# A change to a kernel

A Trainium2 kernel in raw Bass. Each change is traced through the code before it is run; then its result is given, and at the end why.

## The inputs

From the reference program:

~~~python
D_MODEL = 1024
BATCH = 1
SEQ = 256
DEPTH = 2
N_A_LAYERS = DEPTH // 2
N_B_LAYERS = DEPTH - N_A_LAYERS
D_FF = 2816
CONV_WIDTH = 3
N_HEADS = 16
N_KV_GROUPS = 4
HEADS_PER_GROUP = N_HEADS // N_KV_GROUPS
HEAD_DIM = D_MODEL // N_HEADS
N_BRANCH = 3
CMP_BLOCK = 32
CMP_STRIDE = 16
CMP_HIDDEN = 2 * HEAD_DIM
SLC_BLOCK = 64
N_SELECT = 16
WINDOW = 512
Q_BLOCK = 128
N_BUCKETS = 32
MAX_EXACT = N_BUCKETS // 2
MAX_DISTANCE = 4096
EPS = 1e-6
NEG = -1e30
BIG = 1e30
QBLK = 128
NORM_EPS = 1e-6
ROPE_BASE = 10000.0
MAX_POS_OFFSET = 4096
A_HEADS = 8
A_HEAD_DIM = 64
IDX_HEADS = 4
IDX_DIM = 64
DSA_TOPK = 256
A_WIDTH = A_HEADS * A_HEAD_DIM
B_HEADS = 4
B_QK_DIM = 64
B_V_DIM = 128
RET_CHUNK = 128
B_WIDTH = B_HEADS * B_V_DIM
C_HEADS = 4
C_QK_DIM = 64
C_V_DIM = 128
C_WIDTH = C_HEADS * C_V_DIM
D_HEADS = 8
D_NOPE_DIM = 64
D_ROPE_DIM = 32
D_V_DIM = 64
D_Q_LORA = 256
D_KV_LORA = 128
D_WIDTH = D_HEADS * D_V_DIM
EVEN_MIX_WIDTH = A_WIDTH + B_WIDTH
EVEN_IN = sum(EVEN_WIDTHS)
def setup_inputs(seed=0):
    out = dict(first_inputs(seed))
    for name, value in second_inputs(seed + 1).items():
        if name != "x":
            out[name + "_2"] = value
    return out
def setup_inputs(seed=0):
    import zlib
    import numpy as np
    out = dict(_drawn_inputs(seed))
    spreads = {}
    factors = {'ffn2_norm': 3.116,
     'attn_q_norm': 7.746,
     'kv_norm': 5.181,
     'k_norm': 7.448,
     'cmp_pe_k': 4.583,
     'post_norm_2': 3.446,
     'diff_subln_2': 6.727,
     'mla_q_norm_2': 8.0,
     'mla_kv_norm_2': 8.0}
    for name, (base, spread) in spreads.items():
        noise = np.random.default_rng([zlib.crc32(name.encode()), seed]).standard_normal(out[name].shape)
        drawn = base * np.exp(spread * noise) if base else spread * noise
        out[name] = __import__('jax').numpy.asarray(drawn.astype(out[name].dtype))
    for name, factor in factors.items():
        out[name] = (out[name] * factor).astype(out[name].dtype)
    return out
~~~

## The kernel

This version passes the check below. Parts that the changes do not touch are left out, as marked.

~~~python
from contextlib import ExitStack
import numpy as np
import concourse.bass as bass
from concourse import mybir
F32 = mybir.dt.float32
F32R = mybir.dt.float32r
BF16 = mybir.dt.bfloat16
I32 = mybir.dt.int32
ALU = mybir.AluOpType
ACT = mybir.ActivationFunctionType
AX = mybir.AxisListType.X
P = 128
T = 256
# ... lines 14 to 18 left out
ND = 4
# ... lines 20 to 31 left out
C_ID, C_ONE, C_BLK, C_PB, C_PD, C_M, C_DEC, C_FRB, C_FRD, C_PM = (
# ... lines 33 to 68 left out
        row = 32
# ... lines 70 to 74 left out
class Tiles:
    def __init__(self, base, starts):
        self.base, self.starts = base, starts
    def __getitem__(self, key):
        rows, t, cols = key
        return self.base[rows, self.starts[t]:self.starts[t] + T][:, cols]
def build(nc, a, out):
    ctx = ExitStack()
    with ctx:
        def sb(name, shape, dt=F32):
            return ctx.enter_context(nc.sbuf_tensor(name, shape, dt))
        sems = {}
        def S(name):
            if name not in sems:
                sems[name] = ctx.enter_context(nc.semaphore(name))
            return sems[name]
# ... lines 91 to 95 left out
        sqs = sb("sqs", [P, 512])
# ... lines 97 to 106 left out
        gsub, gmq, gmk, gq, gk = par[:, 112:113], par[:, 113:115], par[:, 115:116], par[:, 116:117], par[:, 117:120]
# ... lines 108 to 118 left out
        rt = sb("rt", [P, 512])
        rstd = sb("rstd", [P, 512])
# ... lines 121 to 141 left out
        psum = ctx.enter_context(nc.psum_tensor("psum", [P, 8 * 512], F32))
        bank = [psum[:, 512 * i:512 * (i + 1)] for i in range(8)]
# ... lines 144 to 151 left out
        ident = cst[:, C_ID:C_ID + P]
        blk1 = cst[:, C_BLK:C_BLK + P]
# ... lines 154 to 161 left out
        qT = arena[:, 20:28]
# ... lines 163 to 263 left out
        row = 0
# ... lines 265 to 426 left out
        JOBS = {
            "kv": [fm(0, raw[:, 0:2]), fm(1, raw[:, 2:4]), fm(2, kT[:, 0:2]), nat(3, 0, T, vn[:, 0]),
                   fm(4, kT[:, 2:4]), nat(5, 0, T, vn[:, 1])],
            "q": [fm(0, qT[:, 0:2]), nat(1, 0, 48, gates[:, :, :], ACT.Sigmoid)]
            + [fm(c + 1, qT[:, 2 * c:2 * c + 2]) for c in range(1, 4)],
            "even": [fm(c, bqk[:, 2 * c:2 * c + 2]) for c in range(2)]
            + [fm(2, iq)]
            + [special(3, [("F", 0, lambda w: w[:, 0:P], P), ("F", T, lambda w: w[:, 64:132], 68)],
                       [(ik[64:P], lambda b: b[64:P, 0:T], slice(64, P)),
                        (ik[0:64], lambda b: b[0:64, T:2 * T], slice(0, 64)),
                        (iwT, lambda b: b[64:68, T:2 * T], slice(64, 68))])]
# ... lines 438 to 444 left out
            + [special(1, [("F", 0, lambda w: w[:, 0:P], P)], [(dq[:, 2], lambda b: b[:, 0:T], slice(0, P))])]
            + [special(1, [("F", 0, lambda w: w[:, 64:160], 96)],
                       [(dkr[64:96, :], lambda b: b[64:96, 0:T], slice(64, 96))])]
# ... lines 448 to 465 left out
        def nsa_duos():
            duos = []
            for pair in range(8):
                g, heads = pair // 2, (2 * pair, 2 * pair + 1)
                rows = [slice(0, 64), slice(64, P)]
                q = [qT[r, pair] for r in rows]
                gate = [gates[:, :, 6 * pair + br:6 * pair + br + 4:3].rearrange("p t h -> p h t") for br in range(3)]
                tile = dict(tile=pair, unit=pair, gate=None)
                duos.append(dict(kind="cmp", q=q, k=[kcT[r, g * NC:(g + 1) * NC] for r in rows],
                                 bias=tcmp[:, :].rearrange("p (i n h) -> p h i n", i=2, h=16)[:, 2 * pair:2 * pair + 2],
                                 scale=SQRT_D, v=[vc[:, g * 64:(g + 1) * 64]] * 2, rows=rows, coef=gate[0],
                                 first=True, last=False, **tile))
                for br in range(2):
                    src = [kT if (g % 2) == half else kS for half in range(2)]
                    duos.append(dict(kind="full", q=q, k=[src[i][rows[i], 2 * br + g // 2] for i in range(2)],
                                     bias=t384[:, pair % 2, :, :], scale=SQRT_D,
                                     v=[[vn[:, br, t, g * 64:(g + 1) * 64] for t in range(2)]] * 2, rows=rows,
                                     coef=gate[1 + br], first=False, last=br == 1, **tile))
            return duos
        def even_duos():
            duos = []
            rows = [slice(0, 64), slice(64, P)]
            for pair in range(4):
                duos.append(dict(kind="full", q=[eq[r, pair] for r in rows], k=[ek[r, pair] for r in rows],
                                 bias=dmask[:, None, :].to_broadcast([P, 2, 384]), scale=SQRT_D,
                                 v=[[ev[:, t, h * 64:(h + 1) * 64] for t in range(2)] for h in (2 * pair, 2 * pair + 1)],
                                 rows=rows, coef=None, first=True, last=True, tile=pair, unit=pair, gate=eg[:, pair]))
            return duos
        def odd_duos():
            duos = []
            bias = causal[:, None, :].to_broadcast([P, 2, 384])
            rows = [slice(0, 64), slice(64, P)]
            for h in range(4):
                v = [cv[:, t, h * P:(h + 1) * P] for t in range(2)]
                duos.append(dict(kind="full", q=[cq[r, h] for r in rows], k=[ck[r, h] for r in rows], bias=bias,
                                 scale=SQRT_D, v=[v, v], rows=[slice(0, P)] * 2, coef="lambda", first=True, last=True,
                                 tile=h, unit=h, gate=None))
            for pair in range(4):
                hs = (2 * pair, 2 * pair + 1)
                duos.append(dict(kind="full", q=[q96[0:96, h] for h in hs], k=[k96[0:96, h] for h in hs], bias=bias,
                                 scale=96 ** -0.5, v=[[mv[:, t, h * 64:(h + 1) * 64] for t in range(2)] for h in hs],
                                 rows=rows, coef=None, first=True, last=True, tile=4 + pair, unit=4 + pair,
                                 gate=dg[:, pair]))
            return duos
        STAGES = {"nsa": nsa_duos(), "even": even_duos(), "odd": odd_duos()}
        DBASE, FBASE, UBASE = {}, {}, {}
        m0 = f0 = u0 = 0
        for name, duos in STAGES.items():
            DBASE[name], FBASE[name], UBASE[name] = m0, f0, u0
# ... lines 515 to 519 left out
        TILE_COUNT = {"nsa": {c: c + 1 for c in range(8)}, "even": {0: 9, 1: 10, 2: 11, 3: 12, 4: 13, 5: 13, 6: 14, 7: 14},
                      "odd": {4: 15, 5: 16, 6: 17, 7: 18, 0: 19, 1: 19, 2: 20, 3: 20}}
        @block.tensor
        def _(pe):
            wb = Ring("b")
            n = dict(half=0, rn=0, sq=0, sqn=0, pj=0, ffn=0, hid=0, sa=0, tok=0, copy=0, res=RES)
            mm = nc.tensor.matmul
            pe.sem_inc(wb.free, 2)
            def sum_squares(nacc, w, mat, src=None, dst=None):
                src = sqs[:, :] if src is None else src
                dst = bank[6] if dst is None else dst
                n["sq"] += 1
                pe.wait_ge(S("sq_ready"), n["sq"])
                if dst is bank[6]:
                    pe.wait_ge(S("rt_ready"), n["rn"])
                for t in range(nacc):
# ... lines 536 to 541 stand in the diff
                for j in range(4):
                    n["half"] += 1
                    pe.wait_ge(S("half_ready"), n["half"])
                    m = mm(bank[6][:, 0:T], one1, sqm[:, 2 * j, :], start=j == 0, stop=j == 3)
                m.then_inc(S("ss_ready"), 1)
                n["rn"] += 1
                n["sqn"] += 4
            def sum_pairs():
                pe.wait_ge(S("rt_ready"), n["rn"])
                for j in range(4):
                    pe.wait_ge(S("sqn_ready"), n["sqn"] + j + 1)
                    for t in (2 * j, 2 * j + 1):
                        m = mm(bank[7][:, T:2 * T], one1, sqm[:, t, :], start=t == 0, stop=t == KT - 1)
                m.then_inc(S("ss_ready"), 1)
                n["rn"] += 1
                n["sqn"] += 4
            def turn_rms():
                n["tok"] += 1
                pe.wait_ge(S("rms_ready"), n["tok"])
                for tt in range(2):
                    m = mm(bank[7][:, T - 2 + tt:T - 1 + tt], rln[:, tt * P:(tt + 1) * P], ident[:, 0:1],
                           start=True, stop=True)
                m.then_inc(S("tok_ready"), 1)
            def first_chunk(dsts, cols):
                for k in range(KT):
                    pe.wait_ge(S("gh_ready"), n["hn"] + k + 1)
                    for i, (dst, c) in enumerate(zip(dsts, cols)):
                        wh, wl = c(k)
                        mm(dst, wh, hnh[:, k, :], start=k == 0 and i == 0, stop=False)
                        mm(dst, wl, hnh[:, k, :], start=False, stop=False)
                for k in range(KT):
                    pe.wait_ge(S("hn_ready"), n["hn"] + k + 1)
                    for i, (dst, c) in enumerate(zip(dsts, cols)):
                        m = mm(dst, c(k)[0], hnl[:, k, :], start=False, stop=k == KT - 1 and i == len(dsts) - 1)
                n["hn"] += KT
                return m
            def mm3(dst, wh, wl, xh, xl, start, stop):
                mm(dst, wh, xh, start=start, stop=False)
                mm(dst, wh, xl, start=False, stop=False)
                return mm(dst, wl, xh, start=False, stop=stop)
            def add_rows(i, u, xh, xl, chunks, tiles=None, first=False):
# ... lines 583 to 586 left out
                for o in range(KT):
                    c = slice(o * P, (o + 1) * P)
# ... lines 589 to 593 left out
            def weights(s, g):
                c = slice(g * P, (g + 1) * P)
# ... lines 596 to 602 left out
            def ffn(sums=True, extra=lambda: None, halves=False):
                def up(i, u):
# ... lines 605 to 614 left out
                    for g in range(2):
                        c = slice(g * P, (g + 1) * P)
# ... lines 617 to 640 left out
            def conv():
                def gates_in(i, u):
# ... lines 643 to 650 left out
                    for g, dst in enumerate((bank[b][:, 0:T], bank[b][:, T:2 * T], bank[b + 1][:, 0:T])):
                        if i is FIRST and u == 0 and g < 2:
                            continue
                        if g == 2 and u == 1:
                            pe.wait_ge(S("rt_ready"), n["rn"])
                        if g != 1:
                            pe.wait_ge(S("a_lo"), n["sa"] + 2 * u + g // 2 + 1 + 4 * i)
                        s, c = (n["sa"] + g // 2) % 2, slice(g % 2 * P, g % 2 * P + P)
# ... lines 659 to 675 left out
            def project(name, between=lambda chunk: None):
                jobs = JOBS[name]
                for idx, job in enumerate(jobs):
# ... lines 679 to 695 left out
                    else:
                        for kind, at, cols, m_ in job["parts"]:
                            for k in range(KT):
# ... lines 699 to 702 left out
                                else:
                                    t = slice(m_ * P, (m_ + 1) * P)
# ... lines 705 to 708 left out
                    if idx == 1:
                        turn_rms()
                    if idx == len(jobs) - 1 or jobs[idx + 1]["chunk"] != chunk:
                        between(chunk)
                n["sa"] += len(COLS[name])
            def mix_out(name):
                pe.wait_ge(S("rt_ready"), n["rn"])
                for i, c in enumerate(OUT_ORDER[name]):
                    if c in TILE_COUNT[name]:
                        pe.wait_ge(S("tile_ready"), TILE_COUNT[name][c])
                    add_rows(i // 2, i % 2, hnh[:, c, :], hnl[:, c, :], KT,
                             (row_tile(wbh, wah, i), row_tile(wbl, wal, i)), i == 0)
                n["res"] += RES
                wb.advance(KT)
            def attend(name, between=lambda st: None):
                duos = STAGES[name]
                M, d0, u0_ = len(duos), DBASE[name], UBASE[name]
                for st in range(M + LAG + 1):
                    between(st)
                    if st < M:
                        g, du = d0 + st, duos[st]
                        x0 = 2 * (g % 2)
                        q, k = du["q"], du["k"]
                        if g >= 2:
                            pe.wait_ge(S("max_ready"), g - 1)
                        if du["kind"] == "full":
                            for i in range(2):
                                mm(bank[x0 + i][:, 0:T], q[i][:, P:T], k[i], start=True, stop=True)
                            for i in range(2):
                                x = mm(bank[x0 + i][:, T:384], q[i][:, 0:P], k[i][:, 0:P], start=True, stop=True)
                        else:
                            for t in range(2):
                                for i in range(2):
                                    x = mm(bank[x0 + i][:, t * NC:(t + 1) * NC], q[i][:, t * P:(t + 1) * P], k[i],
                                           start=True, stop=True)
                        x.then_inc(S("s_ready"), 1)
                    if st >= LAG and st - LAG < M:
                        j = st - LAG
                        g, du = d0 + j, duos[j]
# ... lines 748 to 753 left out
                        for i in range(1 if merged else 2):
                            p, b = probs(g)[:, i], bank[6 + i]
                            if du["kind"] == "full":
                                pe.transpose(b[:, 0:P], p[:, T:384], ident)
                                pe.transpose(b[:, P:T], p[:, 0:P], ident)
                                x = pe.transpose(b[:, T:384], p[:, P:T], ident)
                            else:
                                pe.transpose(b[0:NC, 0:P], p[:, 0:NC], ident)
                                x = pe.transpose(b[0:NC, P:T], p[:, NC:2 * NC], ident)
                        x.then_inc(S("pt_ready"), 1)
                    if st >= LAG + 1:
# ... lines 765 to 772 left out
                        rows = du["rows"]
                        if du["kind"] == "cmp":
                            for i in range(2):
                                x = mm(o[rows[i], 0:T], v_[i], pt[i][0:NC, 0:T], start=first, stop=last)
                        elif du["coef"] == "lambda":
                            mm(o[:, 0:T], v_[0][0], pt[0][:, 0:T], start=True, stop=False)
                            x = mm(o[:, P:T], v_[0][1], pt[0][:, T:384], start=False, stop=True)
                        else:
                            for i in range(2):
                                mm(o[rows[i], 0:T], v_[i][0], pt[i][:, 0:T], start=first, stop=False)
                            for i in range(2):
                                x = mm(o[rows[i], P:T], v_[i][1], pt[i][:, T:384], start=False, stop=last)
# ... lines 785 to 789 left out
            for j in range(4):
                for t in range(2):
                    for tt in range(2):
                        x = pe.transpose(bank[j][:, t * T + tt * P:t * T + (tt + 1) * P],
                                         xn[:, tt, (2 * j + t) * P:(2 * j + t + 1) * P], ident)
# ... lines 795 to 797 left out
            mm(bank[7][0:16, 0:EW], rb[:, :], onehot[:, 0:EW], start=True, stop=True).then_inc(S("rows_ready"), 1)
            mm(bank[5][0:16, 0:EW], rb[:, :], onehot[:, EW:2 * EW], start=True, stop=True).then_inc(S("rows_ready"), 1)
# ... lines 800 to 818 left out
            def kv_between(c):
                if c in (3, 5):
                    sum_squares(1, 512, blk1)
            project("kv", kv_between)
            pe.wait_ge(S("cmp_w_loaded"), 32)
            for v in range(2):
                pe.wait_ge(S("blk_ready"), 8 * (v + 1))
                if v == 1:
                    pe.wait_ge(S("rt_ready"), n["rn"])
                for j in range(16):
                    x = mm(bank[7 - v][:, 0:60], w1s[v][:, j, :], blk[:, v, j, :], start=j == 0, stop=j == 15)
                x.then_inc(S("cmp_ready"), 1)
            ffn(sums=False)
            pe.wait_ge(S("hcmp_ready"), 2)
            def q_between(c):
                if c == 0:
                    mm(bank[0][:, 0:60], w2k[:, :], hcmp[:, 0, :], start=True, stop=True)
                    for g in range(4):
# ... lines 837 to 842 stand in the diff
            pe.wait_ge(S("nsa_in"), 1)
# ... lines 844 to 854 stand in the diff
            def index_scores(heads):
                for h in heads:
                    r = slice(64 * (h % 2), 64 * (h % 2) + 64)
                    if h >= 2:
                        pe.wait_ge(S("relu_ready"), h - 1)
                    for tt in range(2):
                        x = mm(bank[h % 2][:, tt * T:(tt + 1) * T], iq[r, h // 2, tt * P:(tt + 1) * P], ik[r, :],
                               start=True, stop=True)
                    x.then_inc(S("idx_ready"), 1)
            def retention_scores(heads):
                for h in heads:
                    r = slice(64 * (h % 2), 64 * (h % 2) + 64)
                    q, k = rot[r, h // 2], rot[r, 2 + h // 2]
# ... lines 868 to 870 left out
                    mm(b[:, 0:T], k[:, 0:P], q, start=True, stop=True)
                    mm(b[:, T:384], k[:, P:T], q[:, P:T], start=True, stop=True).then_inc(S("ret_s"), 1)
            def retention_values(heads):
                for h in heads:
# ... lines 875 to 879 left out
                    mm(o[:, 0:T], bv[:, 0, h * P:(h + 1) * P], p[:, 0:T], start=True, stop=False)
                    mm(o[:, P:T], bv[:, 1, h * P:(h + 1) * P], p[:, T:384], start=False, stop=True
                       ).then_inc(S("ret_o"), 1)
            def even_between(c):
                if c == 2:
                    wait_scaled(pe, PJ["q"] + 2)
                    for j in range(2):
                        x = mm(bank[2 + j][:, :], cst[:, C_PB:C_PB + P],
                               bqk[:, 2 * j:2 * j + 2, :], start=True, stop=True)
                    x.then_inc(S("bswap_ready"), 1)
                elif c == 4:
                    wait_scaled(pe, PJ["q"] + 4)
                    pe.wait_ge(S("rt_ready"), n["rn"])
# ... lines 893 to 902 left out
                elif c == 7:
                    wait_finished(pe, PJ["q"] + 6)
                    pe.wait_ge(S("rt_ready"), n["rn"])
# ... lines 906 to 909 left out
                elif c == 10:
                    pe.wait_ge(S("ret_out"), 4)
                    for j in range(2):
                        x = mm(bank[2 + j][:, :], one1, bqk[:, 2 * j:2 * j + 2, :], start=True, stop=True)
                    x.then_inc(S("gn_sum"), 1)
                elif c in (12, 13):
                    sum_squares(1, 512, one1)
# ... lines 917 to 920 left out
            attend("even")
            mix_out("even")
            sum_residual()
            def odd_between(c):
                if c == 2:
                    sum_squares(2, T, one1)
                elif c == 3:
                    sum_squares(1, T, one1)
                elif c == 4:
                    wait_scaled(pe, PJ["even"] + 3)
                    mm(bank[7][64:96, 0:T], cst[64:96, C_PD + 64:C_PD + 96], dkr[64:96, :], start=True, stop=True
                       ).then_inc(S("dkr_swap"), 1)
                elif c == 5:
                    pe.wait_ge(S("latent_w_loaded"), 32)
                    pe.wait_ge(S("lat_ready"), 1)
                    for h in range(8):
                        for k in range(2):
                            x = mm(bank[h // 2][0:96, h % 2 * T:(h % 2 + 1) * T], uq[:, k, h * 96:(h + 1) * 96],
# ... lines 939 to 941 left out
                elif c == 6:
                    pe.wait_ge(S("rt_ready"), n["rn"])
                    pe.wait_ge(S("dkr_turned"), 1)
                    vcols = ukv.rearrange("p (h c) -> p h c", h=8)[:, :, 64:P]
                    for tt in range(2):
                        x = mm(bank[6 + tt][:, :], dq[:, 2, tt * P:(tt + 1) * P], vcols, start=True, stop=True)
                    x.then_inc(S("mv_mm"), 1)
                elif c == 7:
                    for h in range(8):
                        if h % 2 == 0:
                            pe.wait_ge(S("q96_evac"), h // 2 + 1)
                        x = mm(bank[h // 2][0:64, h % 2 * T:(h % 2 + 1) * T], ukv[:, h * P:h * P + 64],
# ... lines 954 to 956 left out
                elif c == 8:
                    for j in range(4):
                        pe.wait_ge(S("k96_evac"), j + 1)
                        mm(bank[j][0:96, :], cst[0:96, C_PD:C_PD + 96], q96[0:96, 2 * j:2 * j + 2, :],
# ... lines 961 to 963 left out
            def sum_heads(st):
                if st in (9, 10):
                    pe.wait_ge(S("max_ready"), DBASE["odd"] + 7)
# ... lines 967 to 970 left out
            for j in range(4):
                half, tt = j // 2, j % 2
                if Y_BANK[j] == 6:
                    pe.wait_ge(S("rt_ready"), n["rn"])
# ... lines 975 to 987 left out
        def _(act):
# ... lines 989 to 1029 left out
            def squares(srcs, dst=None):
                dst = sqs[:, :] if dst is None else dst
                at = 0
                act.wait_ge(S("ss_ready"), n["rn"])
# ... lines 1034 to 1036 left out
                x.then_inc(S("sq_ready"), 1)
            def take_root(w, inv, dst=None, used=0, src=None):
                dst = rt if dst is None else dst
                src = bank[6] if src is None else src
                act.wait_ge(S("ss_ready"), n["rn"] + 1)
                act.wait_ge(S("rt_used"), n["rn"] - used)
                act.activation(dst[:, 0:w], src[:, 0:w], ACT.Sqrt, bias=eps[:, 0:1], scale=inv
                               ).then_inc(S("rt_ready"), 1)
                n["rn"] += 1
# ... lines 1046 to 1049 left out
            def root_residual(src, wait):
                act.wait_ge(S("ss_ready"), n["rn"])
# ... lines 1052 to 1055 left out
                act.wait_ge(S("ss_ready"), n["rn"] + 1)
                act.wait_ge(S("rt_used"), n["rn"])
                act.activation(rt[:, 0:T], bank[6][:, 0:T], ACT.Sqrt, bias=eps[:, 0:1], scale=1.0 / D
                               ).then_inc(S("rt_ready"), 1)
# ... lines 1060 to 1073 left out
            def deferred_norm(g):
                act.wait_ge(S("ss_ready"), n["rn"])
# ... lines 1076 to 1084 left out
            def root_pairs():
                act.wait_ge(S("ss_ready"), n["rn"] + 1)
                act.wait_ge(S("rt_used"), n["rn"])
                act.activation(rt[:, 0:T], bank[7][:, T:2 * T], ACT.Sqrt, bias=eps[:, 0:1], scale=1.0 / D
                               ).then_inc(S("rt_ready"), 1)
# ... lines 1090 to 1157 left out
            def project(name, between=lambda chunk: None):
                jobs = JOBS[name]
                n["pn"] += 1
                for idx, job in enumerate(jobs):
# ... lines 1162 to 1164 left out
                    if idx == 1:
                        act.wait_ge(S("tok_ready"), n["pn"])
                        link(act.activation(rtok, bank[7][:, T - 2:T], ACT.Copy))
                        act.sem_inc(S("tok_copied"), 1)
# ... lines 1169 to 1195 left out
            def attend(name, behind=lambda st: None):
                duos = STAGES[name]
                M, d0 = len(duos), DBASE[name]
                for st in range(M + LAG + 2):
                    if LAG <= st < M + LAG:
                        g = d0 + st - LAG
                        act.wait_ge(S("pt_ready"), g + 1)
                        if g >= 2:
                            act.wait_ge(S("pv_done"), g - 1)
                        r = slice(2 * (g % 2), 2 * (g % 2) + 2)
                        if duos[st - LAG]["coef"] == "lambda":
                            x = act.activation(ptb[:, 2 * (g % 2), :], bank[6][:, 0:384], ACT.Copy)
                        elif duos[st - LAG]["kind"] == "full":
                            x = act.activation(ptb[:, r, :], two_banks(6, P, 384), ACT.Copy)
                        else:
                            x = act.activation(ptb[0:NC, r, 0:T], two_banks(6, NC, T), ACT.Copy)
                        x.then_inc(S("pt_copied"), 1)
                    if name == "nsa" and st >= LAG + 2 and duos[st - LAG - 2]["last"]:
                        du = duos[st - LAG - 2]
                        act.wait_ge(S("pv_done"), d0 + st - LAG - 1)
                        act.activation(hnh[:, du["tile"], :], bank[4 + du["unit"] % 2][:, 0:T], ACT.Copy
                                       ).then_inc(S("o_hi"), 1)
                    if st < M:
                        g = d0 + st
                        act.wait_ge(S("max_ready"), g + 1)
                        if duos[st]["kind"] == "cmp":
                            p = probs(g)[:, :, 0:2 * NC]
                            x = act.activation(p, p, ACT.Exp)
                        else:
                            for m in range(2):
                                r, p = 2 * (g % ND) + m, probs(g)[:, m]
                                for lo, hi, i in ((0, T, 1), (T, 384, 0)):
                                    x = act.activation(p[:, lo:hi], p[:, lo:hi], ACT.Exp, scale=-1.0,
                                                       bias=nmx[:, r, i:i + 1], accum_out=sm[:, r, i:i + 1])
                        x.then_inc(S("exp_ready"), 1)
                    behind(st)
# ... lines 1232 to 1238 left out
            for half in range(2):
                k = slice(4 * half, 4 * half + 4)
# ... lines 1241 to 1250 left out
            act.sem_inc(S("a_hi"), 1)
# ... lines 1252 to 1255 left out
            act.dma_start(posi[:, :], a["positions_2"].to_broadcast([P, T])).then_inc(S("rest_loaded"), 16)
# ... lines 1257 to 1271 left out
            def kv_between(c):
# ... lines 1273 to 1275 left out
                elif c in (3, 5):
                    take_root(512, 1.0 / 64)
            project("kv", kv_between)
            first_two("ffn")
            act.wait_ge(S("pj_ready"), n["pj"])
            for t in range(KT):
                gained(G_FFN1_1, t)
            for v in range(2):
                act.wait_ge(S("cmp_ready"), v + 1)
                act.activation(hcmp[:, v, :], bank[7 - v][:, 0:60], ACT.Gelu_apprx_tanh).then_inc(S("hcmp_ready"), 1)
            ffn(G_FFN1_1, "q", sums=False)
            deferred_norm(G_MIX_1)
            def q_between(c):
                if c == 0:
                    act.wait_ge(S("kc_ready"), 1)
                    act.activation(vc[:, :], bank[1][0:NC, 0:T], ACT.Copy)
# ... lines 1292 to 1302 stand in the diff
            ffn(G_FFN2_1, "even")
            deferred_norm(G_PRE_0)
            def even_between(c):
                if c == 4:
                    act.wait_ge(S("widx_turned"), 1)
                    act.activation(widx[:, :, :].rearrange("p t h -> p (t h)"), bank[6][:, 0:8], ACT.Copy
                                   ).then_inc(S("widx_ready"), 1)
                if c in (4, 6):
                    for h in (c - 4, c - 3):
                        act.wait_ge(S("idx_ready"), h + 1)
                        if h >= 2:
                            act.wait_ge(S("score_done"), h - 1)
# ... lines 1315 to 1320 left out
                if c in (12, 13):
                    take_root(512, 1.0 / P, (rt, sqs)[c - 12], c - 12)
# ... lines 1323 to 1329 left out
            attend("even")
# ... lines 1331 to 1334 left out
            def odd_between(c):
# ... lines 1336 to 1338 left out
                elif c == 2:
                    take_root(T, 1.0 / 256)
                    squares([(dq[:, 2, :], T)])
                elif c == 3:
                    take_root(T, 1.0 / 128)
# ... lines 1344 to 1362 left out
            def c_norm(st):
                if st in (7, 9):
                    j = (st - 7) // 2
                    act.wait_ge(S("c_out"), j + 1)
                    squares([(cq[:, 2 * j:2 * j + 2, :].rearrange("p t c -> p (t c)"), 512)], (sqs[:, :], rstd[:, :])[j])
                elif st in (10, 11):
                    take_root(512, 1.0 / P, (rt, sqs)[st - 10], st - 10, bank[st - 10])
            attend("odd", c_norm)
# ... lines 1371 to 1378 left out
        def _(v):
            link = Link(v, "dve_link")
            n = dict(rn=0, ffn=0, hid=0, acc=0, sa=0, ra=0, gh=0, sqn=0, pj=0, copy=0)
            v.sem_inc(S("a_free"), 2)
            v.sem_inc(S("hid_ready"), 2)
            v.sem_inc(S("gs_ready"), 2)
            v.sem_inc(S("conv_ready"), 2)
            def inverse_root(w):
                v.wait_ge(S("rt_ready"), n["rn"] + 1)
                link(v.reciprocal(rstd[:, 0:w], rt[:, 0:w]))
                v.sem_inc(S("rt_used"), 1)
                n["rn"] += 1
            def inverse_rms(tokens=False):
                v.wait_ge(S("rt_ready"), n["rn"] + 1)
                link(v.reciprocal(rln, rt[:, 0:T]))
                v.sem_inc(S("rt_used"), 1)
                if tokens:
                    v.sem_inc(S("rms_ready"), 1)
                n["rn"] += 1
            def lo_a(w=T, i=0, u=0):
# ... lines 1399 to 1403 left out
                v.sem_inc(S("a_free"), 1)
# ... lines 1405 to 1446 left out
            def residual(scale, g=None):
# ... lines 1448 to 1454 left out
                v.sem_inc(wb_free, 1)
# ... lines 1456 to 1458 left out
            def post_residual(g, following=None, last=False):
# ... lines 1460 to 1466 left out
                v.sem_inc(wb_free, 1)
# ... lines 1468 to 1485 left out
            def ffn(g, after, sums=True, tasks={}):
# ... lines 1487 to 1489 left out
                def step(i, u, more=True):
                    hs, gs = (n["hid"] + u) % 2, (n["ffn"] + u) % 2
                    v.wait_ge(S("gu_ready"), n["ffn"] + u + 1 + 2 * i)
                    v.tensor_tensor(tmp[:, gs, :].rearrange("p (g c) -> p g c", g=2),
                                    bank[4 + gs][:, :].rearrange("p (g c) -> p g c", g=2),
                                    rln[:, None, :].to_broadcast([P, 2, T]), ALU.mult).then_inc(S("gs_ready"), 1)
# ... lines 1496 to 1526 left out
            def conv(after):
                r2 = rstd[:, 0:T]
                link(v.memset(tmp[:, 0, 0:2], 0.0))
                def first_lows(half):
# ... lines 1531 to 1534 left out
                    if half:
                        x.then_inc(S("a_lo"), 1)
                        v.wait_ge(S("a_lo"), n["sa"] + 1)
                        v.sem_inc(S("a_free"), 1)
# ... lines 1539 to 1563 left out
                def lo_conv(i, u, j):
# ... lines 1565 to 1570 left out
                    v.sem_inc(S("a_free"), 1)
# ... lines 1572 to 1588 left out
            def attend(name, between=lambda st: None, behind=lambda st: None):
# ... lines 1590 to 1592 left out
                for st in range(M + back):
                    between(st)
                    if st < M:
                        g, du = d0 + st, duos[st]
                        x0, r = 2 * (g % 2), slice(2 * (g % ND), 2 * (g % ND) + 2)
                        v.wait_ge(S("s_ready"), g + 1)
# ... lines 1599 to 1618 left out
                    if 1 <= st <= M:
# ... lines 1620 to 1626 left out
                        if du["coef"] is None:
                            v.reciprocal(rs[:, r, :], sm[:, r, :]).then_inc(S("rs_ready"), 1)
# ... lines 1629 to 1652 left out
                    if st >= back and duos[st - back]["last"]:
# ... lines 1654 to 1668 left out
                        if name == "nsa":
                            v.wait_ge(S("o_evac"), u0_ + du["unit"] + 1)
                            v.sem_inc(S("tile_ready"), 1)
# ... lines 1672 to 1674 left out
                        elif tile % 2:
                            v.wait_ge(S("o_evac"), u0_ + du["unit"] + 1)
                            v.sem_inc(S("c_out"), 1)
# ... lines 1678 to 1693 left out
            for half in range(2):
# ... lines 1695 to 1699 left out
                k = slice(4 * half, 4 * half + 4)
# ... lines 1701 to 1704 left out
            v.sem_inc(S("a_lo"), 1)
            v.sem_inc(S("a_free"), 1)
            n["sqn"] += 4
            lo_first("ffn", 1)
            def copy_parameters():
# ... lines 1710 to 1712 left out
                v.sem_inc(S("par_ready"), 1)
            def reduce_angle(ang, col):
# ... lines 1715 to 1722 left out
                v.sem_inc(S("ang_ready"), 1)
# ... lines 1724 to 1741 left out
            def kv_between(c):
                if c in (3, 5):
# ... lines 1744 to 1746 left out
                    link(v.scalar_tensor_tensor(kk, kk, gk[:, 1 + r:2 + r], rstd[:, :], ALU.mult, ALU.mult))
            project("kv", kv_between)
            v.sem_inc(S("kT_ready"), 1)
# ... lines 1750 to 1753 left out
            lo_first("q", 1)
            def normed_queries(j):
                inverse_root(512)
                qq = qT[:, 2 * j:2 * j + 2, :].rearrange("p t c -> p (t c)")
                link(v.scalar_tensor_tensor(qq, qq, gq[:, 0:1], rstd[:, :], ALU.mult, ALU.mult))
            def q_between(c):
                if c == 1:
                    inverse_root(60)
                    link(v.scalar_tensor_tensor(kcT[:, :], kcT[:, :], gk[:, 0:1], rstd[:, 0:60], ALU.mult, ALU.mult))
                elif c in (2, 3):
                    normed_queries(c - 2)
# ... lines 1765 to 1782 stand in the diff
            attend("nsa", late_queries)
            mix_rest("nsa")
            lo_first("ffn", 0)
            residual(1.0, G_FFN2_1)
            lo_first("ffn", 1)
            ffn(G_FFN2_1, "even")
            residual(0.5, G_PRE_0)
            lo_first("even", 1)
            def rotate(i):
                link(v.tensor_tensor(rot[:, i, :], bank[2 + i // 2][:, i % 2 * T:(i % 2 + 1) * T], rope[:, 1, :],
                                     ALU.mult))
                link(v.tensor_tensor(tmp[:, 0, 0:T], bqk[:, i, :], rope[:, 0, :], ALU.mult))
                return link(v.tensor_tensor(rot[:, i, :], rot[:, i, :], tmp[:, 0, 0:T], ALU.add))
            def index_sums(heads):
                for h in heads:
# ... lines 1798 to 1805 left out
                    v.sem_inc(S("score_done"), 1)
# ... lines 1807 to 1812 left out
            def group_root(j):
                v.wait_ge(S("rt_ready"), n["rn"] + 1)
                link(v.reciprocal(rstd[:, 0:512], (rt, sqs)[j][:, 0:512]))
                v.sem_inc(S("rt_used"), 1)
                n["rn"] += 1
            def group_norm(j):
                r2 = bqk[:, 2 * j:2 * j + 2, :].rearrange("p t c -> p (t c)")
                g2 = bg[:, 2 * j:2 * j + 2, :].rearrange("p t c -> p (t c)")
                link(v.tensor_tensor(r2, r2, rstd[:, :], ALU.mult))
# ... lines 1822 to 1836 left out
            def even_between(c):
# ... lines 1838 to 1842 left out
                elif c == 3:
                    rotate(2)
                    rotate(3)
                    v.sem_inc(S("rot_ready"), 1)
# ... lines 1847 to 1859 left out
                elif c == 10:
                    v.wait_ge(S("gn_sum"), 1)
                    for j in range(2):
                        r2 = bqk[:, 2 * j:2 * j + 2, :].rearrange("p t c -> p (t c)")
                        link(v.scalar_tensor_tensor(r2, bank[2 + j][:, :], -1.0 / P, r2, ALU.mult, ALU.add))
                        v.sem_inc(S("gn_centered"), 1)
# ... lines 1866 to 1871 left out
            v.sem_inc(S("dsa_in"), 1)
            attend("even", behind=lambda st: group_root(0) if st == len(STAGES["even"]) else None)
# ... lines 1874 to 1884 left out
            r = slice(64, 96)
# ... lines 1886 to 1893 left out
            def odd_between(c):
                if c == 0:
# ... lines 1896 to 1899 left out
                    v.sem_inc(S("lam_in"), 1)
# ... lines 1901 to 1910 left out
                elif c == 4:
                    v.wait_ge(S("dkr_swap"), 1)
                    link(v.tensor_tensor(tmp[r, 0, 0:T], bank[7][r, 0:T], rope[r, 3, :], ALU.mult))
                    v.sem_inc(S("dkr_turned"), 1)
# ... lines 1915 to 1931 left out
            v.sem_inc(S("odd_in"), 1)
            def c_norm(j):
                v.wait_ge(S("rt_ready"), n["rn"] + (1, 2)[j == 0])
                link(v.reciprocal(rstd[:, 0:512], (rt, sqs)[j][:, 0:512]))
                v.sem_inc(S("rt_used"), 1)
# ... lines 1937 to 1952 left out
        def _(g):
            g.sem_inc(S("b_lo"), 2)
# ... lines 1955 to 1967 left out
            def rows(chunks_):
# ... lines 1969 to 1976 left out
            g.dma_start(lamp[:, :, :], a["diff_lambda_2"].to_broadcast([P, 4, 64])).then_inc(S("lamp_loaded"), 16)
            after_first_a("ffn")
            for c in range(FC):
# ... lines 1980 to 1982 left out
                if c % 2 and c < 16:
                    q = slice(8 * (c - 1), 8 * (c + 1))
                    g.dma_start(fscr[q].rearrange("q h m -> h q m"),
                                frow[0:16, None, 0:BW].to_broadcast([16, 16, BW])).then_inc(S("bias_stored"), 16)
# ... lines 1987 to 2012 left out
            def attend(name):
                for st, du in enumerate(STAGES[name]):
                    g_ = DBASE[name] + st
                    g.wait_ge(S("rs_ready"), g_ + 1)
                    if du["kind"] == "cmp" or du["coef"] == "lambda":
                        continue
                    for i in range(2):
                        r, p = 2 * (g_ % ND) + i, probs(g_)[:, i, 0:T]
                        x = g.tensor_scalar(p, p, rs[:, r, 1:2], None, ALU.mult)
                    x.then_inc(S("p1_scaled"), 1)
# ... lines 2023 to 2056 left out
~~~

## The check

Each version is built for the chip and then run in the instruction-level simulator with its race detector on. The run must end, and the outputs must be finite and agree with the reference within bounds. A version can fail by a data race, a semaphore race, a deadlock, NaN or inf, wrong values, a read of memory that it has not written, or a refusal by the build. The simulator fills memory that was never written with NaN and refuses most reads of bytes that still belong to an earlier tile.

## Change 1, to the kernel above

~~~diff
--- before.py
+++ after.py
@@ -536,6 +536,23 @@
                     m = mm(dst[:, 0:w], mat, src[:, t * w:(t + 1) * w], start=t == 0, stop=t == nacc - 1)
                 m.then_inc(S("ss_ready"), 1)
                 n["rn"] += 1
+            def sum_heads_compact():
+                n["sq"] += 1
+                pe.wait_ge(S("sq_ready"), n["sq"])
+                pe.wait_ge(S("rt_ready"), n["rn"])
+                for r in range(4):
+                    m = mm(bank[6][32 * r:32 * r + 32, 0:P], blk1[:, 48:80], sqs[:, r * P:(r + 1) * P],
+                           start=True, stop=True)
+                m.then_inc(S("ss_ready"), 1)
+                n["rn"] += 1
+            def spread_late(j):
+                pe.wait_ge(S("late_inv"), j + 1)
+                if j >= 1:
+                    pe.wait_ge(S("late_queries"), j)
+                for r in range(4):
+                    rows = slice(32 * r, 32 * r + 32)
+                    m = mm(bank[r][:, 384:512], rstd[rows, T:384], rstd[rows, j * P:(j + 1) * P], start=True, stop=True)
+                m.then_inc(S("late_spread"), 1)
             n["hn"] = 0
             def sum_residual():
                 pe.wait_ge(S("rt_ready"), n["rn"])
@@ -837,6 +854,8 @@
                         x = mm(bank[1][0:NC, g * 64:(g + 1) * 64], hcmp[:, 1, g * NC:(g + 1) * NC], w2v[:, :],
                                start=True, stop=True)
                     x.then_inc(S("kc_ready"), 1)
+                elif c == 4:
+                    sum_heads_compact()
                 else:
                     sum_squares(1, 60 if c == 1 else 512, blk1)
             project("q", q_between)
@@ -844,11 +863,13 @@
             pe.wait_ge(S("swap_kT"), 32)
             def nsa_between(st):
                 if st == 1:
-                    sum_squares(1, 512, blk1)
+                    sum_heads_compact()
                 elif st == 3:
                     pe.wait_ge(S("rt_ready"), n["rn"])
-                elif st in (12, 15, 18, 21):
-                    pe.wait_ge(S("late_queries"), st // 3 - 3)
+                elif st in (6, 11):
+                    spread_late(st // 11)
+                elif st in (12, 18):
+                    pe.wait_ge(S("late_queries"), st // 6 - 1)
             attend("nsa", nsa_between)
             mix_out("nsa")
             ffn()
@@ -1292,11 +1313,11 @@
                     link(act.activation(kcT[:, :], bank[0][:, 0:60], ACT.Copy))
                     squares([(kcT[:, :], 60)])
                 else:
-                    take_root(60 if c == 1 else 512, 1.0 / 64)
+                    take_root({1: 60, 4: P}.get(c, 512), 1.0 / 64)
                     wait_scaled(act, PJ["kv"] + (1 if c == 1 else c + 1))
                     squares(pair(qT, c - 1))
             project("q", q_between)
-            take_root(512, 1.0 / 64, sqs, 1)
+            take_root(P, 1.0 / 64, sqs, 1)
             attend("nsa", lambda st: hi_row(st - 14) if st in (14, 15) else None)
             mix_rest("ffn")
             deferred_norm(G_FFN2_1)
@@ -1765,18 +1786,24 @@
             project("q", q_between)
             wait_finished(v, PJ["q"])
             def late_queries(st):
-                if st in (6, 9, 12, 15):
-                    j, t = 2 + (st - 6) // 6, (st // 3) % 2
-                    if t == 0:
-                        v.wait_ge(S("rt_ready"), n["rn"] + 1)
-                    link(v.reciprocal(rstd[:, 0:T], (rt if j == 2 else sqs)[:, t * T:(t + 1) * T]))
-                    x = v.scalar_tensor_tensor(qT[:, 2 * j + t, :], qT[:, 2 * j + t, :], gq[:, 0:1], rstd[:, 0:T],
-                                               ALU.mult, ALU.mult)
-                    link(x)
+                if st == 2:
+                    link(v.reduce_sum(rstd[:, 384:386], ident[:, 0:P:16].rearrange("p (r h) -> p h r", h=2), AX))
+                    link(v.tensor_copy(rstd[:, T:384].rearrange("p (h c) -> p h c", h=2),
+                                       rstd[:, 384:386, None].to_broadcast([P, 2, 64])))
+                elif st in (3, 5):
+                    j = st // 4
+                    v.wait_ge(S("rt_ready"), n["rn"] + 1)
+                    link(v.reciprocal(rstd[:, j * P:(j + 1) * P], (rt, sqs)[j][:, 0:P]))
+                    v.sem_inc(S("late_inv"), 1)
+                    v.sem_inc(S("rt_used"), 1)
+                    n["rn"] += 1
+                elif st in (8, 13):
+                    j = st // 8 + st // 13
+                    v.wait_ge(S("late_spread"), j)
+                    qq = qT[:, 2 + 2 * j:4 + 2 * j, :].rearrange("p t (h c) -> p (t h) c", h=2)
+                    spread = psum.rearrange("p (b c) -> p b c", c=512)[:, 0:4, 384:512]
+                    link(v.scalar_tensor_tensor(qq, qq, gq[:, 0:1], spread, ALU.mult, ALU.mult))
                     v.sem_inc(S("late_queries"), 1)
-                    if t == 1:
-                        v.sem_inc(S("rt_used"), 1)
-                        n["rn"] += 1
             gc = gates[:, 0, 0:48:3]
             link(v.tensor_scalar(gc, gc, cst[:, C_PM:C_PM + 1], None, ALU.mult))
             v.sem_inc(S("nsa_in"), 1)
~~~

### Trace

1. The diff, hunk by hunk.
 - PE gains `sum_heads_compact`, which writes `bank[6][32r:32r+32, 0:P]` from `blk1[:, 48:80]` and `sqs`.
 - PE gains `spread_late`, which writes `bank[r][:, 384:512]` for r = 0..3 from `rstd`, waits on `late_inv` and `late_queries`, and increments `late_spread`.
 - PE `q_between` uses the compact sum at c == 4.
 - PE `nsa_between` uses the compact sum at st 1, spreads at 6 and 11, and waits on `late_queries` at 12 and 18.
 - ACT `take_root` gets width P for the two late query groups.
 - DVE `late_queries` builds a selector in `rstd[:, T:384]` at st 2, takes reciprocals at 3 and 5, and multiplies from PSUM at 8 and 13.

2. Does the compact sum hold the right numbers? `blk1` is a 64-block matrix of ones, by its use with 1/64. Columns 48..63 belong to head 0 and columns 64..79 to head 1. Output row 32r+i therefore holds head 0 for i < 16 and head 1 for i >= 16, over `sqs` columns r*128..r*128+127. The four results cover all 128 partitions, so `take_root(P, ...)` reads only written bytes. Each output sits in its own quadrant of bank 6. The Trainium skill's PSUM page says a starting matmul clears only the bank and the quadrants it writes, so four `start=True` matmuls do not disturb each other.

3. Is the selector right? `ident[:, 0:P:16]` picks columns 0, 16, ..., 112, and "(r h)" with h = 2 sends column 32r+16h to (r, h). The sum over r is 1 at p = 32r for h = 0 and at p = 32r+16 for h = 1. Broadcast to 64 each, `rstd[rows, T:384]` selects partition 32r for outputs 0..63 and 32r+16 for outputs 64..127. The product puts the head's inverse root on all its 64 rows. K is 32 on both operands, with matching start partitions 0, 32, 64 and 96. The numbers are right.

4. The consumer indices. At st 8, j = 1+0 = 1 gives `qT[:, 4:6]`; at st 13, j = 1+1 = 2 gives `qT[:, 6:8]`. The view "p (t h) c" is [P, 4, 128], with block index 2t+h. `spread` is [P, 4, 128] from banks 0..3, so r = 2t+h matches `sqs` columns r*P. `scalar_tensor_tensor` has one PSUM tensor input, which is legal. PE waits for `late_queries` 1 at st 12 (pair 4) and 2 at st 18 (pair 6), as `qT[r, pair]` needs.

5. Root and buffer counts. DVE at st 3 takes the reciprocal of `rt`, and at st 5 that of `sqs`, each raising `rt_used` once and `n["rn"]` once. The last `take_root(P, ..., sqs, 1)` needs `rt_used >= rn - 1`, so it does not wait for the first reciprocal. It overwrites `sqs` only after `ss_ready`, when the PE has read it. The st 5 write touches `rstd[:, P:T]`, while spread 0 reads `0:P` and `T:384`, so those bytes are disjoint.

6. Can it deadlock? PE st 6 waits for `late_inv` 1, raised by DVE at its st 3, which needs scores 0..2 and the root of c == 4. PE st 11 waits for `late_inv` 2 and `late_queries` 1; the latter is raised at DVE st 8, which needs `late_spread` 1 from PE st 6 and scores up to 7. DVE st 13 needs `late_spread` 2, from PE st 11. Every edge points backwards in step order, so no cycle appears.

7. Who else holds banks 0..3 at the spread? Scores use `x0 = 2 * (g % 2)`: even g in banks 0 and 1, odd g in banks 2 and 3, columns 0:384 ("cmp" fewer). Columns 384:512 are therefore free as bytes. By bank they are not: VectorE reads the scores from those same banks after `v.wait_ge(S("s_ready"), g + 1)`, and `max_ready` marks the end of that use.

8. Run PE around st 6, with base 0 for "nsa". At st 4, `pe.wait_ge(S("max_ready"), 3)` precedes the scores of g = 4 into banks 0 and 1. At st 5 the wait is `max_ready` 4, then scores of g = 5 go into banks 2 and 3 and `s_ready` becomes 6. The later parts of st 5 handle items st-LAG and older, so they cannot await g = 5. `between(6)` then runs `spread_late(0)`, whose only wait is `late_inv >= 1`, met from DVE st 3. The `max_ready` wait for st 6 comes after `between`.

9. The question: can DVE be reading bank 2 or 3 for g = 5 when the spread writes columns 384:512 there? DVE begins it once `s_ready` is 6; the PE goes on without any signal that follows that read. Nothing printed orders the pair. The write spans all 128 partitions, so all four quadrants are shared. The Trainium skill's PSUM page states that a TensorE write and a VectorE access in one bank and quadrant collide even at disjoint columns, and that safety must go by bank and quadrant. The suspicion stands.

10. The reverse direction at st 8. DVE in `between(8)` has finished items 0..7 and reads `384:512` of banks 0..3. The PE needs `max_ready` 7 at st 8 and 8 at st 9, both already possible, so it may write scores 8 and 9 into banks 0..3 during that read. `late_queries` 1 is awaited only at st 11. The same happens at st 13: scores 13 and 14 need `max_ready` 12 and 13, while the wait for `late_queries` 2 stands at st 18. This pair is also unordered.

11. The remaining place: bank 6 at st 1 against the transposes. `sum_heads_compact` waits for `rt_ready`, and st 3 waits for the root again as before; that closes it for LAG at or above 3. LAG's value is left out.

12. Weighing. Arithmetic, indices and semaphore counts close, so wrong values or a hang are unlikely. The spread through the spare columns shares banks 0..3 with VectorE's score reads, and its reads share them with new score writes, with no wait between. The forecast is a PSUM bank conflict at the first spread around st 6, or at the st 8 read. The remaining doubt is that the bytes themselves are disjoint.

Verdict before the run: it fails with a data race (chance of passing: 27 in 100).

### Result

The version failed with a data race.

~~~text
PsumBankConflict: PSUM bank conflict (core 0): PE WRITE(psum) and the earlier DVE READ(psum) both use PSUM bank 0, partitions 0-31, and nothing orders them: the earlier instruction is DVE instruction #596 and engine PE is only synchronized with DVE instructions through #593.
Prior Instruction I-9426 : DVE TENSOR_TENSOR_REDUCE_ADD_MIN out=[dt.float32@pbuf_set+256:[[2304, 128], [1, 128]], dt.float32@nmx_set:[[16, 128], [1, 1]]] in=[dt.float32@psum_set+256:[[4096, 128], [1, 128]], dt.float32@t384_set+1024:[[1536, 128], [1, 128]], 300000000000000000000000000000000000000, -0.125] isa_opcode=174 verify=True op_name=TENSOR_TENSOR_REDUCE_ADD_MIN rd1_en=True subdim=0 shape=CustomDveShape.TTSS imm2=0.0 row=1 perf_max=0 stateful=False 
Current Instruction I-3663 :  PE Matmult wait:S[late_inv]>=1 out=[dt.float32@psum_set+384:[[4096, 128], [1, 128]]] in=[dt.float32@rstd_set:[[512, 32], [1, 128]], dt.float32@rstd_set+256:[[512, 32], [1, 128]]] start_tensor_calc=True stop_tensor_calc=True tile_size=(32, 128) tile_position=(0, 0) 
~~~

## Trying a fix

Step 9 found it: the matmul waiting only for `late_inv` writes `psum+384` in bank 0 while DVE #596 may read scores; PE knows DVE through #593. Step 10 gives the reverse pair. `spread_late` must wait for all issued scores' maxima, then for the multiply before further scores.

~~~diff
--- before.py
+++ after.py
@@ -548,4 +548,5 @@
             def spread_late(j):
                 pe.wait_ge(S("late_inv"), j + 1)
+                pe.wait_ge(S("max_ready"), DBASE["nsa"] + 6 + 5 * j)
                 if j >= 1:
                     pe.wait_ge(S("late_queries"), j)
@@ -554,4 +555,5 @@
                     m = mm(bank[r][:, 384:512], rstd[rows, T:384], rstd[rows, j * P:(j + 1) * P], start=True, stop=True)
                 m.then_inc(S("late_spread"), 1)
+                pe.wait_ge(S("late_queries"), j + 1)
             n["hn"] = 0
             def sum_residual():
@@ -1798,6 +1800,6 @@
                     v.sem_inc(S("rt_used"), 1)
                     n["rn"] += 1
-                elif st in (8, 13):
-                    j = st // 8 + st // 13
+                elif st in (6, 11):
+                    j = st // 5
                     v.wait_ge(S("late_spread"), j)
                     qq = qT[:, 2 + 2 * j:4 + 2 * j, :].rearrange("p t (h c) -> p (t h) c", h=2)
~~~

Before steps 6 and 11, 6 and 11 scores are issued, so `max_ready` of 6 and 11 covers every score read. The multiply at the same DVE step raises `late_queries` before the PE writes more scores, which closes both directions. The new risk is a deadlock, if left-out DVE lines raise `max_ready` one step late or need output from a later PE step. The printed waits suggest neither, so a pass is likely. Chance of passing: 77 in 100.

The patched version passed the check.

The run confirms that the handshake is free of the conflict and of deadlock in the simulator; the patched version was not run on a chip. It cures both directions: `max_ready` 6 and 11 precede the spreads, and `late_queries` precedes the next scores. It gives up the overlap of scores with spread and multiply. The waits at st 12 and 18, and the one under `if j >= 1`, are now redundant. That left-out lines raise `max_ready` in time was a guess, which the pass supports.

## Why change 1 failed

By the Trainium skill's PSUM page, a TensorE write and a VectorE access are kept apart by bank and quadrant, whichever columns they touch. In the starting kernel the score reads were safe because PE wrote banks 0-3 here only after `pe.wait_ge(S("max_ready"), g - 1)`.

On a chip, accesses that overlap in time would raise `PSUM_COLLISION` and corrupt the read, by the same page; whether they do is not run.

The trace in hindsight. The forecast was right. Steps 8 and 9 decided it and hold: `between(6)` precedes the st 6 `max_ready` wait, so only duos 0 to 3 are known finished. Step 9 followed duo 5 in banks 2 and 3; the reported pair is duo 4 in bank 0, open by the same count, since duo 4 needs `max_ready` 5. Step 12's doubt about disjoint bytes is settled by the message. Step 10's second hazard, the st 8 and st 13 reads against new scores, was never reported by a run; the patched version closes it by multiplying at st 6 and 11 and holding the PE until `late_queries` rises. Step 11 and part of step 8 rested on the left-out `LAG`.

To carry over. When a change borrows spare columns of PSUM banks in a double-buffered loop, recount which duo the last wait before the new write proves finished, and check every other engine's access to those banks in the quadrants that the change touches, not just those columns.
